# A change to a kernel

A Trainium2 kernel in raw Bass. Each change is traced through the code before it is run; then its result is given, and at the end why.

## The inputs

From the reference program:

~~~python
D_MODEL = 2048
BATCH = 1
SEQ = 512
DEPTH = 1
DEC_BATCH = 8
DEC_SEQ = 8
PAST_LEN = 4096
PAGE_SIZE = 128
D_PLE = 256
NORM_EPS = 1e-6
M_WIDTH = D_MODEL // 2
M_HEADS = 4
M_DH = M_WIDTH // M_HEADS
M_CONV = 4
M_CHUNK = 64
A_WIDTH = D_MODEL - M_WIDTH
A_HEADS = 16
A_DH = A_WIDTH // A_HEADS
A_KV = 4
A_GROUP = A_HEADS // A_KV
CMP_STRIDE = 16
CMP_LEN = 2 * CMP_STRIDE
CMP_HID = 64
SLC_BLK = 64
SLC_TOPN = 16
WINDOW = 512
Q_BLOCK = 128
KV_WIDTH = 6 * A_KV * A_DH
IN_SIZES = (M_WIDTH, M_WIDTH, M_WIDTH, M_HEADS, M_HEADS, A_WIDTH, KV_WIDTH, 3 * A_HEADS, A_WIDTH)
D_IN = sum(IN_SIZES)
SPLIT_AT = tuple(int(v) for v in np.cumsum(IN_SIZES)[:-1])
kernel_name = "hymba_mlstm_nsa_decoder_step"
~~~

The reference program's inputs, by name, type and shape:

~~~text
x_prompt: float32 [1, 512, 2048]
x_sample: float32 [8, 8, 2048]
cache_nsa_kv: float32 [1, 320, 128, 4, 4, 64]
cache_win_kv: float32 [1, 8, 512, 2, 4, 64]
state_mlstm_C: float32 [1, 8, 4, 256, 256]
state_mlstm_n: float32 [1, 8, 4, 256]
state_mlstm_m: float32 [1, 8, 4]
state_mlstm_conv: float32 [1, 8, 3, 1024]
page_table: int32 [8, 32]
p_prompt: float32 [1, 1, 512, 256]
p_sample: float32 [1, 8, 8, 256]
norm_w: float32 [1, 2048]
w_in: float32 [1, 2048, 6712]
m_conv_w: float32 [1, 4, 1024]
m_conv_b: float32 [1, 1024]
m_wq: float32 [1, 4, 256, 256]
m_wk: float32 [1, 4, 256, 256]
m_wv: float32 [1, 4, 256, 256]
m_b_i: float32 [1, 4]
m_b_f: float32 [1, 4]
m_norm_w: float32 [1, 4, 256]
a_q_norm: float32 [1, 64]
a_k_norm: float32 [1, 3, 64]
cmp_pe: float32 [1, 2, 32, 64]
cmp_w1: float32 [1, 2, 32, 64, 64]
cmp_w2: float32 [1, 2, 64, 64]
w_out: float32 [1, 2048, 2048]
ple_proj: float32 [1, 256, 2048]
ple_norm: float32 [1, 2048]
ple_gate: float32 [1, 2048, 2048]
~~~

## The kernel

This version passes the check below. Parts that the changes do not touch are left out, as marked.

~~~python
from contextlib import ExitStack
import numpy as np
import concourse.bass as bass
from concourse import mybir
F32 = mybir.dt.float32
F32R = mybir.dt.float32r
I32 = mybir.dt.int32
BF16 = mybir.dt.bfloat16
ALU = mybir.AluOpType
ACT = mybir.ActivationFunctionType
AX = mybir.AxisListType.X
P = 128
# ... lines 13 to 16 left out
TS = 8
# ... lines 18 to 25 left out
MH, MD, MW = 4, 256, 1024
CONV = 4
AH, AD, KV = 16, 64, 4
GRP = AH // KV
AW = 1024
SEG, CLEN = 16, 32
BLK, TOPN = 64, 16
WIN = 512
CH = 512
# ... lines 35 to 38 left out
NCMP_P = TP // SEG - 1
NCMP_S = PAST // SEG - 1
NBLK = PAST // BLK + 1
# ... lines 42 to 49 left out
UNITS_EARLY = 18
class Chain:
    def __init__(self, eng, sem, base=0):
        self.eng, self.sem, self.base, self.n = eng, sem, base, 0
    def __call__(self, ins):
        self.n += 1
        ins.then_inc(self.sem, 1)
        self.eng.wait_ge(self.sem, self.base + self.n)
class Semaphores:
    def __init__(self, nc):
        self.nc, self.stack, self.nums = nc, ExitStack(), []
    def __enter__(self):
        return self
    def __call__(self, name):
        handle = self.stack.enter_context(self.nc.semaphore(name))
        self.nums.append(handle.num)
        return handle
    def __exit__(self, *failed):
        if not any(failed):
            nums = sorted(self.nums)
            starts = [n for n in nums if n - 1 not in nums]
            for start in starts:
                end = next(n for n in range(start, max(nums) + 2) if n not in nums)
                self.nc.all_engine_barrier(sems_to_clear=range(start, end))
        self.stack.close()
# ... lines 75 to 83 left out
    return sum(1 for kind, _ in ITEMS[:j + 1] if kind in kinds)
def project_in(nc, B, a, o):
    HALF, HK, RING = T // 2, KD // 2, 3
    STORED = ("cmp", "key", "val", "u", "az")
    halved = lambda ap: ap.rearrange("p (x t) -> p x t", x=2)
    with Semaphores(nc) as sem, ExitStack() as ctx:
        sb = lambda n, s, d=F32: ctx.enter_context(nc.sbuf_tensor(n, s, d, side="right"))
        ps = lambda n, s: ctx.enter_context(nc.psum_tensor(n, s, F32))
# ... lines 92 to 95 left out
        sq, rk, rstd = sb("p_square", [P, T]), sb("p_rk", [P, T]), sb("p_rstd", [P, T])
# ... lines 97 to 105 left out
        mm = ps("mm", [P, 3, 2, CH])
# ... lines 107 to 119 left out
        act_step, dve_step = sem("p_act_step"), sem("p_dve_step")
        block = ctx.enter_context(nc.Block())
        SMALL = 11
        @block.sync
        def _(sp):
# ... lines 125 to 179 left out
        def _(pe):
# ... lines 181 to 236 left out
        def _(act):
# ... lines 238 to 253 left out
            def first(j):
                kind, n = ITEMS[j]
                src = stg[:, j % 3, :]
                if kind == "cmp":
                    act.wait_ge(evac, j + 1)
                    cc, gp = n // 2, n % 2
# ... lines 260 to 285 left out
            def second(j):
# ... lines 287 to 337 left out
        def _(dve):
# ... lines 339 to 383 left out
            def convolve(j):
# ... lines 385 to 387 left out
                prompt, sample = c[:, 0:TP], c[:, TP:T].rearrange("p (b x) -> p b x", x=TS)
# ... lines 389 to 398 left out
            def second(j):
# ... lines 400 to 422 left out
            def first(j):
# ... lines 424 to 479 left out
        def _(pool):
            step = Chain(pool, pool_step)
            g = nc.gpsimd
            step(g.memset(B.ident[:], 0.0))
            step(g.affine_select(out=B.ident[:], in_=B.ident[:], compare_op=ALU.not_equal, fill=1.0, base=0,
                                 pattern=[[-1, P]], channel_multiplier=1))
            g.iota(row[:], pattern=[[0, 1]], base=0, channel_multiplier=1)
            g.iota(col32, pattern=[[1, 32]], base=0, channel_multiplier=0, allow_small_or_imprecise_dtypes=True)
            g.iota(col128, pattern=[[1, P]], base=0, channel_multiplier=0)
            g.iota(part[:], pattern=[[0, 1]], base=0, channel_multiplier=1,
                   allow_small_or_imprecise_dtypes=True).then_inc(iotas, 1)
            step(g.memset(B.causal[:], 0.0))
            step(g.affine_select(out=B.causal[:], in_=B.causal[:], compare_op=ALU.is_ge, fill=NEG, base=0,
                                 pattern=[[-1, P]], channel_multiplier=1))
            step(g.memset(B.cmpmask[:], 0.0))
            g.affine_select(out=B.cmpmask[:], in_=B.cmpmask[:], compare_op=ALU.is_ge, fill=NEG, base=-(CLEN - 1),
                            pattern=[[P, 4], [-SEG, 32]], channel_multiplier=1).then_inc(ident_ready, 1)
            pool.wait_ge(ident_ready, 1)
            g.tensor_copy(B.ident16[:], B.ident[:])
            g.memset(B.upad[:, :, 0:CONV - 1], 0.0)
            pool.wait_ge(small_in, 16 * SMALL)
            g.tensor_copy(B.upad[:, :, PADW:].rearrange("p f (b x) -> p f b x", x=SPAD)[:, :, :, 0:CONV - 1], hist[:]).then_inc(padded, 1)
def mlstm_units():
    first = lambda h: [("q", h, 0), ("q", h, 1), ("k", h, 0), ("k", h, 1)]
# ... lines 504 to 523 left out
def mlstm_heads(nc, B, a, o):
# ... lines 525 to 527 left out
    units, number, by_act, by_dve = mlstm_units()
    WCOL = [0, TP, 2 * TP - P, 3 * TP - 3 * P]
    with Semaphores(nc) as sem, ExitStack() as ctx:
        sb = lambda n, s, d=F32, side=None: ctx.enter_context(nc.sbuf_tensor(n, s, d, side=side))
        ps = lambda n, s: ctx.enter_context(nc.psum_tensor(n, s, F32))
# ... lines 533 to 559 left out
        pj = ps("m_pj", [P, RING, CH])
        st = ps("m_st", [P, 2, CH])
        nm = ps("m_nm", [P, 2, CH])
# ... lines 563 to 569 stand in the diff
        ends = lambda r: r[:, TP:T].rearrange("p (b t) -> p b t", t=TS)
        w_in = B.head_w_in
# ... lines 572 to 577 left out
        pj_done, pj_act, pj_dve, qs_done, qs_read = sem("pj_done"), sem("pj_act"), sem("pj_dve"), sem("qs_done"), sem("qs_read")
        arg_ready, e_ready, e_masked = sem("arg_ready"), sem("e_ready"), sem("e_masked")
# ... lines 580 to 585 stand in the diff
        @block.sync
        def _(sp):
            def weights(h):
                if h >= MH:
                    return
                if h >= 2:
                    sp.wait_ge(pj_done, number["va", h - 1, 1] + 1)
# ... lines 593 to 615 left out
            sp.wait_ge(u_packed, 1)
            sp.dma_start(o["conv_fm"], last_u[:].rearrange("p f j -> p (f j)")).then_inc(stored, 16)
            sp.wait_ge(rows_ready, 1)
            sp.dma_start(o["m_rows"], rm).then_inc(stored, 16)
            for h in range(MH):
                if h == MH - 1:
                    sp.wait_ge(pj_done, number["va", h, 1] + 1)
                    sp.dma_start(B.cw1, a["cmp_w1"]).then_inc(B.cw_in, 16)
                for own in ((slice(0, NB),) if h < MH - 1 else (slice(0, 4), slice(4, NB))):
                    sp.wait_ge(pj_dve, by_dve["cs", h, 2 * own.stop - 1])
                    sp.dma_start(o["state_sample"][h][:, own], state[:, h % 2, own]).then_inc(state_out[h % 2], 16)
                sp.wait_ge(pj_act, by_act["cp", h, 1])
                sp.dma_start(o["state_prompt"][h], cst[:]).then_inc(stored, 16)
                gates(h + 1)
                weights(h + 2)
                states(h + 2)
                sp.wait_ge(cat_ready, 3 * h + 3)
                sp.dma_start(B.cat_dram[2 * h:2 * h + 2].rearrange("k p t -> p k t"), hcat).then_inc(stored, 16)
            sp.wait_ge(stored, 16 * (2 + 2 * MH))
            for i in range(2):
                sp.wait_ge(state_out[i], 16 * MH // 2 + (16 if i == (MH - 1) % 2 else 0))
        @block.tensor
        def _(pe):
            mm, tp = nc.tensor.matmul, nc.tensor.transpose
            def bank(u):
                r = number[u]
# ... lines 642 to 648 left out
            def keys_queries(h, behind):
                pe.wait_ge(w_in[h % 2], 16 * (h // 2 + 1))
                pe.wait_ge(ch_in[h % 2], 16 * (h // 2 + 1))
                for i, kind in enumerate(("q", "k")):
                    for dt in range(2):
# ... lines 654 to 656 left out
                        last.then_inc(pj_done, 1)
# ... lines 658 to 720 left out
            def from_state(h):
# ... lines 722 to 730 left out
                last.then_inc(pj_done, 1)
            def numerators(h):
                pe.wait_ge(ones_ready, 1)
                pe.wait_ge(pj_act, by_act["v", h, 4])
                for j in range(5):
                    s = 5 * h + j
                    pe.wait_ge(st_used, s + 1)
# ... lines 738 to 747 left out
            def memories(h, which):
                for i in which:
                    b, dt = i // 2, i % 2
                    rows, x = slice(32 * (b % 4), 32 * (b % 4) + 32), b // 4
                    if i == 0:
                        pe.wait_ge(pj_dve, max(by_dve["ta", h, 1], by_dve["va", h, 1]))
                    mm(bank(("cs", h, i))[:, 0:MD2], ks[rows, x, dt * P:(dt + 1) * P], vs[rows, x, :],
                       start=True, stop=True).then_inc(pj_done, 1)
            def prompt_memory(h):
                for dt in range(2):
                    out = bank(("cp", h, dt))
# ... lines 759 to 764 stand in the diff
                    pe.wait_ge(h_ready, 5 * h + t + 1)
                    if t in (2, 4):
                        pe.wait_ge(cat_ready, 3 * h + t // 2)
                    for dt in range(2):
                        last = tp(ht[:, t % 2, dt, 0:n], hv[0:n, t, dt * P:(dt + 1) * P], B.ident[0:n, 0:n])
# ... lines 770 to 775 left out
            for t, (t0, n) in enumerate(TILES):
                for i, r in enumerate((gg, rm, rw)):
                    last = tp(pcol[0:n, t, i, :], r[:, t0:t0 + n], B.ident[0:MH, 0:MH])
            last = tp(pcol[0:TSA, 4, 3, :], rdec, B.ident[0:MH, 0:MH])
            for x in range(2):
                last = tp(pcola[:, x, :], rwq[:, x * P:(x + 1) * P], B.ident[0:MH, 0:MH])
# ... lines 782 to 785 left out
            for h in range(MH):
# ... lines 787 to 789 left out
                    keys_queries(h + 1, True)
                else:
# ... lines 792 to 797 stand in the diff
                    spread_out(h + 1)
# ... lines 799 to 815 stand in the diff
            step = Chain(act, act_step)
            def done(u):
                act.wait_ge(pj_done, number[u] + 1)
                return pj[:, number[u] % RING, :]
            def keys_queries(h):
                if h >= 1:
# ... lines 822 to 824 left out
                    act.wait_ge(pj_done, number["ta", h - 1, 1] + 1)
                for dst, kind, sc in ((qh, "q", 1.0), (kh, "k", 1.0 / 16)):
                    for dt in range(2):
                        s_.activation(dst[:, dt, 0:TP], done((kind, h, dt)), ACT.Copy, scale=sc).then_inc(pj_act, 1)
# ... lines 829 to 835 left out
            def values(h):
                for t, (t0, n) in enumerate(TILES):
                    src = done(("v", h, t))
                    s_.activation(vh[0:n, t, 0:MD], src[0:n, 0:MD], ACT.Copy).then_inc(pj_act, 1)
            def keys_high(h):
                if h >= 1:
                    act.wait_ge(pj_done, number["cs", h - 1, 2 * NB - 1] + 1)
                for x in range(2):
                    s_.activation(ks[:, x, :], done(("ta", h, x))[:, 0:MD], ACT.Copy, scale=cola[:, 1, x, h:h + 1]).then_inc(ks_high, 1)
            def values_high(h):
                if h >= 1:
                    act.wait_ge(pj_done, number["cs", h - 1, 2 * NB - 1] + 1)
                for x in range(2):
                    s_.activation(vs[:, x, 0:MD], done(("va", h, x))[:, 0:MD], ACT.Copy, scale=signs[:, 2:3]).then_inc(vs_high, 1)
# ... lines 850 to 854 left out
            def featured(h, i):
                act.wait_ge(turned, 3 * h + i + 1)
                if i < 2:
                    dst = hcat[:, :, 2 * i * P:(2 * i + 2) * P].rearrange("p x (t c) -> p t x c", t=2)
                    s_.activation(dst, ht[:], ACT.Copy).then_inc(cat_ready, 1)
                else:
                    s_.activation(hcat[:, :, TP:T], ht[:, 0, :, 0:TSA], ACT.Copy).then_inc(cat_ready, 1)
            def weights(h):
                for i in range(5):
                    act.wait_ge(arg_ready, 5 * h + i + 1)
                    x = weights_of(i) if i < 4 else wgts[:]
                    s_.activation(x, x, ACT.Exp, scale=-1.0).then_inc(e_ready, 1)
            act.wait_ge(gates_biased, 1)
            s_.activation(gf, B.grow[32:32 + MH, :], ACT.Copy).then_inc(moved, 1)
            act.wait_ge(abs_ready, 1)
            step(s_.activation(gneg, gneg, ACT.Exp, scale=-1.0))
            s_.activation(gneg, gneg, ACT.Ln, bias=1.0).then_inc(ln_ready, 1)
# ... lines 872 to 879 left out
            s_.activation(cols[0:TSA, 4, 1, :], pcol[0:TSA, 4, 1, :], ACT.Exp, scale=-1.0)
            s_.activation(cols[:, 0:4, 2, :], pcol[:, 0:4, 2, :], ACT.Exp)
            s_.activation(cola[:, 0], pcola, ACT.Exp)
            s_.activation(cols[0:TSA, 4, 2:4, :], pcol[0:TSA, 4, 2:4, :], ACT.Exp).then_inc(cols_ready, 1)
# ... lines 884 to 887 left out
            for h in range(MH):
                src = done(("I", h, 0))
                if h >= 1:
                    act.wait_ge(hv_ready, 5 * h)
                s_.activation(inter[:], src[0:TSA, 0:MD1], ACT.Copy, scale=cols[0:TSA, 4, 3, h:h + 1]).then_inc(pj_act, 1)
# ... lines 893 to 900 stand in the diff
                    ms = hms[0:n, h, j:j + 1]
# ... lines 902 to 907 stand in the diff
                        act.wait_ge(stored, 16 * (2 + 2 * h))
                    s_.activation(cst[:, dt, :], src[:, 0:MD1], ACT.Copy).then_inc(pj_act, 1)
                if h + 1 < MH:
                    spread_in(h + 1)
                    values(h + 1)
# ... lines 913 to 929 stand in the diff
            g = nc.gpsimd
            def sample_u(h):
                if h >= 1:
                    pool.wait_ge(pj_done, number["va", h - 1, 1] + 1)
                for kt in range(2):
                    src = B.upad[:, 2 * h + kt, PADW:].rearrange("p (b x) -> p b x", x=SPAD)[:, :, CONV - 1:SPAD]
                    g.tensor_copy(us[:, kt, :].rearrange("p (b x) -> p b x", x=TS), src)
                    last = g.tensor_copy(quads(usq[:, kt, :]), src.unsqueeze(2).to_broadcast([P, NB, 4, TS]))
                last.then_inc(us_ready, 1)
            def keys_spread(h):
                pool.wait_ge(qs_read, h + 1)
                if h >= 1:
                    pool.wait_ge(pj_done, number["ta", h - 1, 1] + 1)
# ... lines 943 to 989 left out
        def _(dve):
# ... lines 991 to 1021 left out
            def values_low(h):
                for x in range(2):
                    src = done(("va", h, x))
                    dve.wait_ge(vs_high, 2 * h + x + 1)
                    v.scalar_tensor_tensor(vs[:, x, 0:MD], src[:, 0:MD], part[:, 2:3], vs[:, x, 0:MD].bitcast(F32), ALU.mult,
                                           ALU.add).then_inc(pj_dve, 1)
            def weighted_scores(h):
                for i in range(5):
                    s = 5 * h + i
                    if i < 4:
# ... lines 1032 to 1034 left out
                        v.tensor_tensor(x, st[:, s % 2, 0:TP - i * P], x, ALU.mult).then_inc(st_used, 1)
                    else:
# ... lines 1037 to 1039 left out
                        v.tensor_tensor(wgts[:], st[0:TSA, s % 2, 0:TSA], wgts[:], ALU.mult).then_inc(st_used, 1)
# ... lines 1041 to 1045 left out
            def outputs(h):
# ... lines 1047 to 1049 left out
                for j in range(5):
# ... lines 1051 to 1054 left out
                    if j == 4:
                        dve.wait_ge(pj_act, by_act["I", h, 0])
                        step(v.tensor_tensor(nums[:], num, inter[:], ALU.add))
# ... lines 1058 to 1060 left out
                    step(v.tensor_tensor(den, num[:, MD:MD1], den, ALU.max))
                    step(v.reciprocal(den, den))
# ... lines 1063 to 1069 stand in the diff
                    src = done(("cs", h, i))
                    v.scalar_tensor_tensor(state[:, h % 2, b, dt, :], state[:, h % 2, b, dt, :], decbc[:, h, b:b + 1],
                                           src[:, 0:MD1], ALU.mult, ALU.add).then_inc(pj_dve, 1)
            v.tensor_scalar(B.grow[0:64, :], B.grow[0:64, :], B.bif[0:64, 0:1], None, ALU.add).then_inc(gates_biased, 1)
# ... lines 1074 to 1112 left out
            for h in range(MH):
                weighted_scores(h)
                dve.wait_ge(state_in[h % 2], 16 * (h // 2 + 1))
# ... lines 1116 to 1130 stand in the diff
    numbers = [sp.value_load(B.ptab[0:1, u * UP + i:u * UP + i + 1], min_val=0, max_val=a["pages"].shape[0] - 1) for i in range(UP)]
    for i, page in enumerate(numbers):
        sp.dma_start(B.comp[:, (u % 2) * UP + i, :], a["pages"][bass.ds(page, 1), :, 0:CH].rearrange("x p c -> p (x c)")).then_inc(
            B.comp_in[u % 2], 16)
# ... lines 1135 to 1143 left out
    last = nc.tensor.matmul(pH[half_unit % len(pH)][:], B.cw1[:, x, k, :], B.comp[:, slot:slot + UP, k * 64 + x * 32:k * 64 + x * 32 + 32],
                            start=k == 0, stop=k == 7)
    if k == 7:
        last.then_inc(B.h_done, 1)
def hidden_split(nc, act, B, pH, half_unit):
# ... lines 1149 to 1154 left out
    nc.scalar.activation(B.hid[rows, c, q * UC:(q + 1) * UC], pH[half_unit % len(pH)][0:64, :], ACT.Copy)
    nc.scalar.activation(B.htmp[rows, u % 2, :], pH[half_unit % len(pH)][64:128, :], ACT.Copy).then_inc(B.h_split, 1)
def hidden_added(nc, dve, B, u):
    c, q = divmod(u, NPG // UP)
    lost = 0 if q else KV
# ... lines 1160 to 1230 stand in the diff
    NF = AH // 2
    duos = [(f, y, qt) for f in range(NF) for y in range(2) for qt in range(4)]
# ... lines 1233 to 1235 left out
    with Semaphores(nc) as sem, ExitStack() as ctx:
        sb = lambda n, s, d=F32: ctx.enter_context(nc.sbuf_tensor(n, s, d))
        ps = lambda n, s: ctx.enter_context(nc.psum_tensor(n, s, F32))
        pc, pcT = sb("a_pc", [P, KV, 4 * GRP, 32]), sb("a_pcT", [P, KV, TP])
        cmx, csum = sb("a_cmax", [P, KV, 4 * GRP]), sb("a_csum", [P, KV, 4 * GRP])
# ... lines 1241 to 1243 left out
        pS, pT, pO = ps("a_pS", [P, 2, 2, CH]), ps("a_pT2", [P, 2, CH]), ps("a_pO", [P, CH])
        pH = [ps("a_pH", [P, UC])]
# ... lines 1246 to 1248 left out
        s_done, max_ready, p_ready, recip, scaled, t_done = (sem(n) for n in (
            "a_s", "a_max", "a_prob", "a_recip", "a_scaled", "a_t"))
        t_copied, o_done, out_ready = sem("a_copied"), sem("a_o"), sem("a_out")
        dve_step = sem("a_dve")
        block = ctx.enter_context(nc.Block())
# ... lines 1254 to 1260 stand in the diff
            def gate(f):
                if f >= NAZ:
                    pool.wait_ge(out_ready, f - NAZ + 1)
                pool.dma_start(az[:, f % NAZ, :], B.az_dram[f, :, 0:TP]).then_inc(az_in[f % NAZ], 16)
            for f in range(NAZ):
                gate(f)
            for f in range(NF):
                if f < NF - 1:
                    pool.wait_ge(out_ready, f + 1)
                    pool.dma_start(B.cat_dram[8 + f, :, 0:TP], cat[:, f % 2, :]).then_inc(stored[f % 2], 16)
                if f + NAZ < NF:
                    gate(f + NAZ)
        @block.tensor
        def _(pe):
            mm, tp = nc.tensor.matmul, nc.tensor.transpose
# ... lines 1276 to 1361 left out
        def _(act):
# ... lines 1363 to 1406 left out
        def _(dve):
# ... lines 1408 to 1436 left out
            def scale(d):
# ... lines 1438 to 1477 left out
def attend_samples(nc, B, a, o):
    NC, NQ, QP = NCMP_S, PAST // CH, NPG // 4
    NH, PARTS = KV * NC, NQ + 1
    with Semaphores(nc) as sem, ExitStack() as ctx:
        sb = lambda n, s, d=F32: ctx.enter_context(nc.sbuf_tensor(n, s, d))
        ps = lambda n, s: ctx.enter_context(nc.psum_tensor(n, s, F32))
        kvp = sb("s_kv", [P, NPG, CH])
        wnd, cw2 = sb("s_wnd", [P, 2 * 2 * WIN]), sb("s_cw2", [P, P])
        SC = sb("s_scores", [P, PAST + TSA])
        sig = sb("s_sigmoid", [P, KV * PAST // SEG])
        hidg = sb("s_hidg", [P, KV, NC + 1])
        kcn, kcms = sb("s_kcn", [P, 2, KV * AD]), sb("s_kcms", [P, 2 * KV])
        kcT, vc = sb("s_kcT", [P, 2, 256]), sb("s_vc", [P, 2, KV * AD])
        probT = sb("s_probT", [P, 2, 4, P])
        pgp, imp, top = sb("s_pgp", [32, 264]), sb("s_imp", [32, 72]), sb("s_top", [32, 2, 8])
        bias = sb("s_bias", [P, NBLK])
# ... lines 1494 to 1500 left out
        csq = SC[:, 3072:3584]
# ... lines 1502 to 1504 left out
        gate = sig[:, 0:NH]
# ... lines 1506 to 1517 left out
        ss_done, sc_evac, mx_ready, p_ready, t_done, t_copied, pv_done = (sem(n) for n in (
            "s_ss", "s_sce", "s_mxr", "s_p", "s_t", "s_tc", "s_pv"))
        sig_ready, hid_ready, kv_done, kc_copied, ms_ready, rstd_ready, kcn_ready, kt_done, kcT_ready = (
            sem(n) for n in ("s_sig", "s_hid", "s_kvd", "s_kcc", "s_ms", "s_rstd", "s_kcnr", "s_kt", "s_kcTr"))
        x_ready, xa_done, out_ready = sem("s_x"), sem("s_xa"), sem("s_outr")
        act_step, dve_step, pool_step = sem("s_act_step"), sem("s_dve_step"), sem("s_pool_step")
        block = ctx.enter_context(nc.Block())
# ... lines 1525 to 1527 left out
        def _(sp):
            sp.dma_start(wnd[:], a["win_pages"][0]).then_inc(wnd_in, 16)
            load_unit(sp, B, a, UNITS_EARLY + 1)
            load_kv(sp, 0, 0)
            load_kv(sp, 0, 2)
            for b in range(NB):
                u = UNITS_EARLY + 2 + 2 * b
                if u < NU:
                    load_unit(sp, B, a, u)
                if b + 1 < NB:
                    sp.wait_ge(wo_done, b + 1)
                    sp.dma_start(wnd[:], a["win_pages"][b + 1]).then_inc(wnd_in, 16)
                if u + 1 < NU:
                    load_unit(sp, B, a, u + 1)
                if b + 1 < NB:
                    sp.wait_ge(pv_done, PARTS * b + 2)
                    load_kv(sp, b + 1, 0)
                    sp.wait_ge(pv_done, PARTS * b + 6)
                    load_kv(sp, b + 1, 2)
            sp.wait_ge(hid_ready, NB)
            for i, n in enumerate((64, 48, 16)):
                sp.wait_ge(B.cat_stored[i], n)
            w_out = a["w_out"].rearrange("(k p) n -> p k n", p=P)
            for ks in (slice(0, KD // 2), slice(KD // 2, KD)):
                sp.dma_start(B.w_raw0[:, ks, :], w_out[:, ks, 0:2 * P]).then_inc(B.w_first, 16)
            for i in range(4):
                n = T if i < 2 else TP
                sp.dma_start(B.feat[:, 4 * i:4 * i + 4, 0:n], B.cat_dram[4 * i:4 * i + 4, :, 0:n].rearrange("k p t -> p k t")).then_inc(B.cat_in[i], 16)
        @block.tensor
        def _(pe):
            mm, tp = nc.tensor.matmul, nc.tensor.transpose
# ... lines 1559 to 1713 left out
        def _(act):
            s_ = nc.scalar
            step = Chain(act, act_step)
            def split(b, i):
# ... lines 1718 to 1732 left out
            for b in range(NB):
# ... lines 1734 to 1751 left out
                s_.activation(kcT[:, :, 0:NC], pS[:, 0, :].rearrange("p (g n) -> p g n", g=2)[:, :, 0:NC], ACT.Copy,
                              scale=B.knwc[:, 2:3]).then_inc(kcT_ready, 1)
# ... lines 1754 to 1779 left out
        def _(dve):
# ... lines 1781 to 1907 left out
        def _(pool):
            step = Chain(pool, pool_step)
            g = nc.gpsimd
            step(g.memset(mine[:], 1.0))
            step(g.affine_select(out=mine[:], in_=mine[:], compare_op=ALU.is_ge, fill=0.0, base=0, pattern=[[-TS, NB]], channel_multiplier=1))
            g.affine_select(out=mine[:], in_=mine[:], compare_op=ALU.is_ge, fill=0.0, base=TS - 1, pattern=[[TS, NB]],
                            channel_multiplier=-1).then_inc(mine_ready, 1)
            load_kv(pool, 0, 1)
            load_kv(pool, 0, 3)
            pool.dma_start(az[:], B.az_dram[:, :, TP:T].rearrange("f p t -> p f t")).then_inc(az_in, 16)
            for b in range(NB - 1):
                pool.wait_ge(pv_done, PARTS * b + 4)
                load_kv(pool, b + 1, 1)
                pool.wait_ge(pv_done, PARTS * (b + 1))
                load_kv(pool, b + 1, 3)
# ... lines 1923 to 1926 left out
def project_out(nc, B, a, o):
    HALF, WCH = T // 2, 2 * P
    NC = D // WCH
    halves = [slice(0, HALF), slice(HALF, T)]
    with Semaphores(nc) as sem, ExitStack() as ctx:
        sb = lambda n, s, d=F32: ctx.enter_context(nc.sbuf_tensor(n, s, d))
        ps = lambda n, s: ctx.enter_context(nc.psum_tensor(n, s, F32))
# ... lines 1934 to 1940 left out
        sq, total, rstd = (B.region[:, i * T:(i + 1) * T] for i in range(3))
        gate = B.region[:, 3 * T:5 * T].rearrange("p (s t) -> p s t", s=2)
        mm, pp, tr = ps("o_mm", [P, 2, 2, CH]), ps("o_pp", [P, 2, CH]), ps("o_tr", [P, 2, CH])
# ... lines 1944 to 1947 left out
        squared, summed, ssq_done, rstd_ready = sem("o_squared"), sem("o_summed"), sem("o_ssq_done"), sem("o_rstd_ready")
# ... lines 1949 to 1951 left out
        act_step, dve_step = sem("o_act"), sem("o_dve")
        block = ctx.enter_context(nc.Block())
        w_view = [a[name].rearrange("(k p) n -> p k n", p=P) for name in ("w_out", "ple_gate")]
        proj_view = a["ple_proj"].rearrange("(k p) n -> p k n", p=P)
        halved = lambda ap: ap.rearrange("p (x t) -> p x t", x=2)
# ... lines 1957 to 1960 left out
        def _(sp):
            def load(c):
                w, n = divmod(c, NC)
                if c >= 2:
                    sp.wait_ge(wlo_done, tiles_done(2 * c - 2))
                for ks in (slice(0, KD // 2), slice(KD // 2, KD)):
                    sp.dma_start(raw[c % 2][:, ks, :], w_view[w][:, ks, n * WCH:(n + 1) * WCH]).then_inc(w_in[c % 2], 16)
                if w == 1:
                    sp.wait_ge(mm_done, 2 * c - 4)
                    sp.dma_start(proj[:, n % 3], proj_view[:, :, n * WCH:(n + 1) * WCH]).then_inc(proj_in[n % 3], 16)
            def store(j):
                rows, first = slice(j * P, (j + 1) * P), 0
                if j == KD - 1:
                    first = HALF
                    sp.wait_ge(y_ready, KD)
                    sp.dma_start(o["y_prompt"][rows, 0:HALF], h[:, j, 0:HALF]).then_inc(stored, 16)
                sp.wait_ge(y_ready, j + 1 if j < KD - 1 else KD + 1)
                sp.dma_start(o["y_prompt"][rows, first:TP], h[:, j, first:TP]).then_inc(stored, 16)
                sp.dma_start(o["y_sample"][j * P:(j + 1) * P, :], h[:, j, TP:T]).then_inc(stored, 16)
            load(1)
            sp.dma_start(pfm, a["p_fm"]).then_inc(p_in, 16)
            for i in range(4):
                sp.wait_ge(lo_done, 4 * i + 4)
                sp.dma_start(h[:, quarter(i), :], a["x_fm"][:, quarter(i), :]).then_inc(x_in[i], 16)
            for c in range(2, 2 * NC):
                load(c)
                if c - NC >= 3:
                    store(2 * (c - NC) - 6)
                    store(2 * (c - NC) - 5)
            for j in range(KD - 6, KD):
                store(j)
            sp.wait_ge(stored, 32 * KD + 16)
        @block.tensor
        def _(pe):
# ... lines 1995 to 2051 left out
        def _(act):
# ... lines 2053 to 2111 left out
        def _(dve):
# ... lines 2113 to 2171 left out
        def _(pool):
            for j in range(KD):
                pool.wait_ge(squared, j + 1)
                if j == 0:
                    nc.gpsimd.tensor_copy(total[:], sq[:]).then_inc(summed, 1)
                else:
                    pool.wait_ge(summed, j)
                    nc.gpsimd.tensor_tensor(total[:], total[:], sq[:], ALU.add).then_inc(summed, 1)
def slot_outs(units, slot, outdma, u, nstg):
    return sum(1 for v in outdma if v <= u and slot[v] % nstg == slot[u] % nstg)
def step_kernel(nc, a, o):
    ctx = ExitStack()
    with ctx:
        B = Buffers()
        sb = lambda n, s, d=F32: ctx.enter_context(nc.sbuf_tensor(n, s, d))
        B.ones = sb("ones", [P, P])
        B.eps = sb("eps", [P, 1])
        B.plenw = sb("plenw", [P, KD])
        mixers = ctx.enter_context(ExitStack())
        mix = lambda n, s, d=F32: mixers.enter_context(nc.sbuf_tensor(n, s, d))
        B.ident = mix("ident", [P, P])
        B.fold = mix("fold", [P, 32])
        B.unfold = mix("unfold", [32, P])
        B.winmask = mix("winmask", [P, TS])
        B.row_tf = mix("row_tf", [P, 1])
        B.col8 = mix("col8", [P, TS])
        B.normw = mix("normw", [P, KD])
        B.convw = mix("convw", [P, 8, CONV])
        B.convb = mix("convb", [P, 8])
        B.qnw = mix("qnw", [P, 1])
        B.knwc = mix("knwc", [P, 3])
        B.knw = mix("knw", [P, 3 * AD])
        B.cw2 = mix("cw2", [P, AD])
        B.bif = mix("bif", [P, 1])
        B.m0 = mix("m0_row", [MH, NB])
        B.ptab = mix("ptab", [1, NB * NPG], I32)
        B.hbias, B.hbias_neg = mix("hbias", [P, 1]), mix("hbias_neg", [P, 1])
        B.qblk = mix("qblk", [P, 2, NB, 64])
        B.ksel_new = mix("ksel_new", [P, 2, TSA])
        B.kwin_new = mix("kwin_new", [P, 2, TSA])
        B.vsel_new = mix("vsel_new", [TSA, KV * AD])
        B.vwin_new = mix("vwin_new", [TSA, KV * AD])
        B.gsig = mix("gsig", [P, 5, 3 * AH])
        B.region = ctx.enter_context(nc.sbuf_tensor("region", [P, 24 * P], F32, side="right"))
        B.in_raw = B.region[:].rearrange("p (r k c) -> p r k c", r=3, k=KD // 2)
        B.head_w = B.region[:].rearrange("p (x i k c) -> p x i k c", x=2, i=3, k=2)
        B.cw1 = B.region[:, 0:16 * P].rearrange("p (x k c) -> p x k c", x=2, k=8)
        B.row_sum, B.row_max = (B.region[:, (16 + i) * P:(17 + i) * P].rearrange("p (d g) -> p d g", g=2) for i in range(2))
        B.cpe = mix("cmp_pe_in", [P, 2, 2, 8])
        B.head_w_in = [ctx.enter_context(nc.semaphore(f"head_w_in{i}")) for i in range(2)]
        B.cw_in = ctx.enter_context(nc.semaphore("cw_in"))
        B.win_kept = ctx.enter_context(nc.semaphore("win_kept"))
        B.comp_in = [ctx.enter_context(nc.semaphore(f"comp_in{i}")) for i in range(2)]
        B.cat_stored = [ctx.enter_context(nc.semaphore(f"cat_stored{i}")) for i in range(3)]
        B.cat_in = [ctx.enter_context(nc.semaphore(f"cat_in{i}")) for i in range(4)]
        B.w_first = ctx.enter_context(nc.semaphore("w_first"))
        B.h_done, B.h_split, B.h_sum = (ctx.enter_context(nc.semaphore(n)) for n in ("h_done", "h_split", "h_sum"))
        B.cat_dram = nc.dram_tensor("cat_scratch", (KD, P, T), F32, kind="Internal").ap()
        B.gates_dram = nc.dram_tensor("gates_scratch", (2, T, MW), F32, kind="Internal").ap()
        B.ch_dram = nc.dram_tensor("conv_scratch", (8, P, T), F32, kind="Internal").ap()
        B.az_dram = nc.dram_tensor("az_scratch", (8, P, T), F32, kind="Internal").ap()
        with ExitStack() as prompt:
            hold = lambda c, n, s, d=F32: c.enter_context(nc.sbuf_tensor(n, s, d))
            B.causal, B.ident16 = hold(prompt, "causal", [P, P], BF16), hold(prompt, "ident16", [P, P], BF16)
            B.cmpmask = hold(prompt, "cmpmask", [P, 4, 32])
            land = hold(prompt, "landing", [P, KD * T])
            B.xraw = land[:, 0:KD * T].rearrange("p (k t) -> p k t", k=KD)
            B.qT = land[:, 0:8 * TP].rearrange("p (h t) -> p h t", h=8)
            B.ksel, B.kwin = hold(prompt, "ksel", [P, 2, T]), hold(prompt, "kwin", [P, 2, T])
            B.cmpin = land[:, 8 * TP:12 * TP].rearrange("p (t c) -> p t c", t=4)
# ... lines 2242 to 2248 stand in the diff
                project_in(nc, B, a, o)
                mlstm_heads(nc, B, a, o)
            B.wide = ctx.enter_context(nc.sbuf_tensor("wide", [P, NPG * CH], F32, side="right"))
# ... lines 2252 to 2265 stand in the diff
        project_out(nc, B, a, o)
def lay_out(i):
# ... lines 2268 to 2322 left out
def kernel(**inputs):
# ... lines 2324 to 2337 left out
    prompt, sample = out["state_prompt"].transpose(0, 2, 1, 3), out["state_sample"].transpose(2, 0, 3, 1, 4)
# ... lines 2339 to 2343 left out
~~~

## The check

Each version is built for the chip and then run in the instruction-level simulator with its race detector on. The run must end, and the outputs must be finite and agree with the reference within bounds. A version can fail by a data race, a semaphore race, a deadlock, NaN or inf, wrong values, a read of memory that it has not written, or a refusal by the build. The simulator fills memory that was never written with NaN and refuses most reads of bytes that still belong to an earlier tile.

## Change 1, to the kernel above

~~~diff
--- before.py
+++ after.py
@@ -563,7 +563,15 @@
         ht = ps("m_ht", [P, 2, 2, P])
         pcol, pb = ht[:].rearrange("p x y c -> p (x y c)")[:, 0:80].rearrange("p (t w h) -> p t w h", t=5, w=4), st
         pbias, ph = st[:, 0, 0:4].rearrange("p (c x) -> p c x", c=2), st[:, 1, 0:2 * P].rearrange("p (c n) -> p c n", c=2)
+        pk, pv = st[0:32, 0, 2 * P:4 * P], st[:, 1, 2 * P:4 * P]
+        pt = st[:, 0, P:P + 64].rearrange("p (x n) -> p x n", x=2)
         halves = sb("cp_bias_halves", [P, 2])
+        NC = NCMP_P
+        first, second = B.cmpin[:, 0, 0:P], B.cmpin[:, 0, P:2 * P]
+        hid, gate = B.cmpin[:, 0, 2 * P:2 * P + 4 * NC], B.cmpin[:, 0, 3 * P:3 * P + 4 * NC]
+        hidg = B.cmpin[:, 1, 0:KV * NC].rearrange("p (g n) -> p g n", g=KV)
+        kf, csq = (x.rearrange("p (g d) -> p g d", g=KV) for x in (B.cmpin[0:NC, 0, 0:2 * P], B.cmpin[0:NC, 1, P:3 * P]))
+        cms = B.cmpin[0:NC, 1, 448:448 + KV]
         pcola = ht[:].rearrange("p x y c -> p (x y c)")[:, 80:88].rearrange("p (x h) -> p x h", x=2)
         quads = lambda r: r.rearrange("p (b m t) -> p b m t", m=4, t=TS)
         four = lambda r: r.rearrange("p (b t) -> p b t", t=TS).unsqueeze(2).to_broadcast([r.shape[0], NB, 4, TS])
@@ -580,6 +588,8 @@
         qz_ready, st_done, st_used, nm_done = (sem(n) for n in ("qz_ready", "st_done", "st_used", "nm_done"))
         signed, cola_ready, ks_high, vs_high = (sem(n) for n in ("m_signed", "m_cola_ready", "m_ks_high", "m_vs_high"))
         khq_ready, biased, halved, hid_done = (sem(n) for n in ("m_khq_ready", "cp_biased", "cp_bias_halved", "cp_hid_done"))
+        split, summed_up, exp_done, hid_ready, kv_done, ms_ready, rstd_ready, k_ready, t_done = (sem(n) for n in (
+            "cp_split", "cp_summed", "cp_exp", "cp_hid_ready", "cp_kv", "cp_ms_ready", "cp_rstd", "cp_kready", "cp_t"))
         hv_ready, rms_ready, h_ready, turned, cat_ready = (sem(n) for n in ("hv_ready", "rms_ready", "h_ready", "m_turned", "m_cat"))
         dve_step, act_step, pool_step = sem("m_dve"), sem("m_act"), sem("m_pool")
         block = ctx.enter_context(nc.Block())
@@ -759,6 +769,25 @@
                     for i in range(4):
                         last = mm(out[:, 0:MD1], kw[:, i, dt * P:(dt + 1) * P], vh[:, i, :], start=i == 0, stop=i == 3)
                     last.then_inc(pj_done, 1)
+            def compressed_bias():
+                pe.wait_ge(B.cw_in, 32)
+                pe.wait_ge(st_used, 5 * MH)
+                for c in range(2):
+                    for k in range(8):
+                        last = mm(pbias[:, c, :], B.cw1[:, c, k, :], B.cpe[:, c, :, k], start=k == 0, stop=k == 7)
+                last.then_inc(biased, 1)
+            def compressed_hidden(c):
+                for k in range(8):
+                    last = mm(ph[:, c, :], B.cw1[:, c, k, :], B.cmpin[:, :, k * 64 + c * 32:k * 64 + c * 32 + 32], start=k == 0, stop=k == 7)
+                last.then_inc(hid_done, 1)
+            def compressed_kv():
+                pe.wait_ge(hid_ready, 1)
+                for g in range(KV):
+                    mm(pk[0:NC, g * AD:(g + 1) * AD], hidg[0:64, g, :], B.cw2[0:64, :], start=True, stop=True)
+                for j in range(GRP):
+                    for g in range(KV):
+                        last = mm(pv[32 * j:32 * j + NC, g * AD:(g + 1) * AD], hidg[64:128, g, :], B.cw2[64:128, :], start=True, stop=True)
+                last.then_inc(kv_done, 1)
             def features(h, i):
                 for t in (2 * i, 2 * i + 1)[:5 - 2 * i]:
                     n = TILES[t][1]
@@ -792,6 +821,10 @@
                     for i in range(3):
                         features(h - 1, i)
                         memories(h, range(5 * i, 5 * i + (5 if i < 2 else 6)))
+                        if i == 0:
+                            compressed_bias()
+                        else:
+                            compressed_hidden(i - 1)
                 numerators(h)
                 prompt_memory(h)
                 if h + 1 < MH:
@@ -799,17 +832,13 @@
                     values(h + 1)
                     values_stacked(h + 1)
                     keys_turned(h + 1)
-            pe.wait_ge(B.cw_in, 32)
-            for c in range(2):
-                for k in range(8):
-                    last = mm(pbias[:, c, :], B.cw1[:, c, k, :], B.cpe[:, c, :, k], start=k == 0, stop=k == 7)
-            last.then_inc(biased, 1)
+            compressed_kv()
             for i in range(3):
                 features(MH - 1, i)
-            for c in range(2):
-                for k in range(8):
-                    last = mm(ph[:, c, :], B.cw1[:, c, k, :], B.cmpin[:, :, k * 64 + c * 32:k * 64 + c * 32 + 32], start=k == 0, stop=k == 7)
-            last.then_inc(hid_done, 1)
+            pe.wait_ge(k_ready, 1)
+            for gp in range(2):
+                last = tp(pt[:, gp, 0:NC], kf[:, 2 * gp:2 * gp + 2, :].rearrange("p x d -> p (x d)"), B.ident[0:NC, 0:NC])
+            last.then_inc(t_done, 1)
         @block.scalar
         def _(act):
             s_ = nc.scalar
@@ -893,8 +922,18 @@
                 if h + 1 < MH:
                     keys_queries(h + 1)
                 else:
-                    for i in range(3):
-                        featured(h - 1, i)
+                    featured(h - 1, 0)
+                    act.wait_ge(biased, 1)
+                    for c in range(2):
+                        for x in range(2):
+                            last = s_.activation(halves[64 * c:64 * c + 64, x:x + 1], pbias[64 * x:64 * x + 64, c, x:x + 1], ACT.Copy)
+                    last.then_inc(halved, 1)
+                    featured(h - 1, 1)
+                    featured(h - 1, 2)
+                    act.wait_ge(hid_done, 2)
+                    for c in range(2):
+                        s_.activation(first[64 * c:64 * c + 64, :], ph[0:64, c, :], ACT.Copy)
+                        s_.activation(second[64 * c:64 * c + 64, :], ph[64:128, c, :], ACT.Copy).then_inc(split, 1)
                 for j in range(5):
                     n = TILES[j][1]
                     act.wait_ge(hv_ready, 5 * h + j + 1)
@@ -902,6 +941,9 @@
                     step(s_.activation(hsq[0:n, :], hv[0:n, j, :], ACT.Square, accum_out=ms))
                     step(s_.activation(ms, ms, ACT.Ln, bias=B.eps[0:n, 0:1], scale=1.0 / MD))
                     s_.activation(ms, ms, ACT.Exp, scale=-0.5).then_inc(rms_ready, 1)
+                    if h == MH - 1 and j == 0:
+                        act.wait_ge(summed_up, 1)
+                        s_.activation(gate, hid, ACT.Exp, bias=B.hbias_neg[:, 0:1], scale=-1.0).then_inc(exp_done, 1)
                 for dt in range(2):
                     src = done(("cp", h, dt))
                     if dt == 0 and h >= 1:
@@ -913,17 +955,13 @@
                     weights(h + 1)
                     values_high(h + 1)
                     keys_high(h + 1)
-            act.wait_ge(biased, 1)
-            for c in range(2):
-                for x in range(2):
-                    last = s_.activation(halves[64 * c:64 * c + 64, x:x + 1], pbias[64 * x:64 * x + 64, c, x:x + 1], ACT.Copy)
-            last.then_inc(halved, 1)
             for i in range(3):
                 featured(MH - 1, i)
-            act.wait_ge(hid_done, 1)
-            for c in range(2):
-                s_.activation(B.cmp_first[64 * c:64 * c + 64, :], ph[0:64, c, :], ACT.Copy)
-                s_.activation(B.cmp_second[64 * c:64 * c + 64, :], ph[64:128, c, :], ACT.Copy)
+            act.wait_ge(ms_ready, 1)
+            step(s_.activation(cms, cms, ACT.Ln, bias=B.eps[0:NC, 0:1], scale=1.0 / AD))
+            s_.activation(cms, cms, ACT.Exp, scale=-0.5).then_inc(rstd_ready, 1)
+            act.wait_ge(t_done, 1)
+            s_.activation(B.kcT[:, :, 0:NC], pt[:, :, 0:NC], ACT.Copy)
         @block.gpsimd
         def _(pool):
             step = Chain(pool, pool_step)
@@ -1063,7 +1101,32 @@
                     v.scalar_tensor_tensor(hv[0:n, j, :], num[:, 0:MD], den, sgo[0:n, j, :], ALU.mult, ALU.mult).then_inc(hv_ready, 1)
                     if j >= 1:
                         gated(h, j - 1)
+                    if h == MH - 1 and j == 1:
+                        compressed_gate()
                 gated(h, 4)
+            def compressed_sum():
+                dve.wait_ge(halved, 1)
+                step(v.tensor_tensor(B.hbias[:], halves[:, 0:1], halves[:, 1:2], ALU.add))
+                v.tensor_scalar(B.hbias_neg[:], B.hbias[:], -1.0, None, ALU.mult)
+                dve.wait_ge(split, 2)
+                v.tensor_tensor(hid, first[:, 0:4 * NC], second[:, 4:4 * NC + 4], ALU.add).then_inc(summed_up, 1)
+                v.memset(B.vblk.rearrange("p g a d -> p (g a d)"), 0.0)
+            def compressed_gate():
+                dve.wait_ge(exp_done, 1)
+                step(v.tensor_scalar(gate, gate, 1.0, None, ALU.add))
+                step(v.reciprocal(gate, gate))
+                v.scalar_tensor_tensor(hidg.rearrange("p g n -> p n g"), hid.rearrange("p (n g) -> p n g", g=KV), B.hbias[:, 0:1],
+                                       gate.rearrange("p (n g) -> p n g", g=KV), ALU.add, ALU.mult).then_inc(hid_ready, 1)
+            def compressed_keys():
+                dve.wait_ge(kv_done, 1)
+                step(v.tensor_copy(kf, pk[0:NC, :].rearrange("p (g d) -> p g d", g=KV)))
+                step(v.tensor_tensor(csq, kf, kf, ALU.mult))
+                v.tensor_reduce(cms, csq, AX, ALU.add).then_inc(ms_ready, 1)
+                for j in range(GRP):
+                    v.tensor_copy(B.vblk[32 * j:32 * j + NC, :, j, :], pv[32 * j:32 * j + NC, :].rearrange("p (g d) -> p g d", g=KV))
+                dve.wait_ge(rstd_ready, 1)
+                step(v.tensor_tensor(kf, kf, cms.unsqueeze(2).to_broadcast([NC, KV, AD]), ALU.mult))
+                v.tensor_tensor(kf, kf, B.knw[0:NC, 0:AD].unsqueeze(1).to_broadcast([NC, KV, AD]), ALU.mult).then_inc(k_ready, 1)
             def memories(h):
                 for i in range(2 * NB):
                     b, dt = i // 2, i % 2
@@ -1116,15 +1179,15 @@
                 memories(h)
                 if h + 1 < MH:
                     sample_queries(h + 1)
+                else:
+                    compressed_sum()
                 outputs(h)
                 if h + 1 < MH:
                     dve.wait_ge(spread_used, h + 2)
                     arguments(h + 1)
                     values_low(h + 1)
                     weighted_keys(h + 1)
-            dve.wait_ge(halved, 1)
-            step(v.tensor_tensor(B.hbias[:], halves[:, 0:1], halves[:, 1:2], ALU.add))
-            v.tensor_scalar(B.hbias_neg[:], B.hbias[:], -1.0, None, ALU.mult)
+            compressed_keys()
 def load_unit(sp, B, a, u):
     if u >= 2:
         sp.wait_ge(B.h_done, 2 * (u - 1))
@@ -1160,71 +1223,6 @@
     dve.wait_ge(B.h_split, 2 * u + 2)
     x = B.hid[:, c, q * UC - KV + lost:(q + 1) * UC - KV]
     nc.vector.tensor_tensor(x, x, B.htmp[:, u % 2, lost:UC], ALU.add).then_inc(B.h_sum, 1)
-def compress_prompt(nc, B, a):
-    NC = NCMP_P
-    with Semaphores(nc) as sem, ExitStack() as ctx:
-        sb = lambda n, s, d=F32: ctx.enter_context(nc.sbuf_tensor(n, s, d))
-        ps = lambda n, s: ctx.enter_context(nc.psum_tensor(n, s, F32))
-        first, second = B.cmp_first, B.cmp_second
-        hid, gate = sb("cp_hid", [P, 4 * NC]), sb("cp_gate", [P, 4 * NC])
-        hidg = sb("cp_hidg", [P, KV, NC])
-        sq, ms = sb("cp_sq", [32, KV, AD]), sb("cp_ms", [32, KV])
-        kf = sb("cp_kf", [32, KV, AD])
-        pk, pv, pt = ps("cp_pk", [32, KV * AD]), ps("cp_pv", [P, KV * AD]), ps("cp_pt", [P, 2, 32])
-        summed_up, exp_done, hid_ready = (sem(n) for n in ("cp_summed", "cp_exp", "cp_hid_ready"))
-        kv_done, ms_ready, rstd_ready, k_ready, t_done = (sem(n) for n in ("cp_kv", "cp_ms_ready", "cp_rstd", "cp_kready", "cp_t"))
-        dve_step, act_step = sem("cp_dve"), sem("cp_act")
-        block = ctx.enter_context(nc.Block())
-        @block.sync
-        def _(sp):
-            load_unit(sp, B, a, 0)
-            load_unit(sp, B, a, 1)
-        @block.tensor
-        def _(pe):
-            pe.wait_ge(hid_ready, 1)
-            for g in range(KV):
-                nc.tensor.matmul(pk[0:NC, g * AD:(g + 1) * AD], hidg[0:64, g, :], B.cw2[0:64, :], start=True, stop=True)
-            for j in range(GRP):
-                for g in range(KV):
-                    last = nc.tensor.matmul(pv[32 * j:32 * j + NC, g * AD:(g + 1) * AD], hidg[64:128, g, :], B.cw2[64:128, :],
-                                            start=True, stop=True)
-            last.then_inc(kv_done, 1)
-            pe.wait_ge(k_ready, 1)
-            for gp in range(2):
-                last = nc.tensor.transpose(pt[:, gp, 0:NC], kf[0:NC, 2 * gp:2 * gp + 2, :].rearrange("p x d -> p (x d)"), B.ident[0:NC, 0:NC])
-            last.then_inc(t_done, 1)
-        @block.scalar
-        def _(act):
-            s_ = nc.scalar
-            step = Chain(act, act_step)
-            act.wait_ge(summed_up, 1)
-            s_.activation(gate[:], hid[:], ACT.Exp, bias=B.hbias_neg[:, 0:1], scale=-1.0).then_inc(exp_done, 1)
-            act.wait_ge(ms_ready, 1)
-            step(s_.activation(ms[0:NC, :], ms[0:NC, :], ACT.Ln, bias=B.eps[0:NC, 0:1], scale=1.0 / AD))
-            s_.activation(ms[0:NC, :], ms[0:NC, :], ACT.Exp, scale=-0.5).then_inc(rstd_ready, 1)
-            act.wait_ge(t_done, 1)
-            s_.activation(B.kcT[:, :, 0:NC], pt[:, :, 0:NC], ACT.Copy)
-        @block.vector
-        def _(dve):
-            v = nc.vector
-            step = Chain(dve, dve_step)
-            step(v.memset(B.vblk[:].rearrange("p g a d -> p (g a d)"), 0.0))
-            v.tensor_tensor(hid[:], first[:, 0:4 * NC], second[:, 4:4 * NC + 4], ALU.add).then_inc(summed_up, 1)
-            dve.wait_ge(exp_done, 1)
-            step(v.tensor_scalar(gate[:], gate[:], 1.0, None, ALU.add))
-            step(v.reciprocal(gate[:], gate[:]))
-            v.scalar_tensor_tensor(hidg[:].rearrange("p g n -> p n g"), hid[:].rearrange("p (n g) -> p n g", g=KV), B.hbias[:, 0:1],
-                                   gate[:].rearrange("p (n g) -> p n g", g=KV), ALU.add, ALU.mult).then_inc(hid_ready, 1)
-            dve.wait_ge(kv_done, 1)
-            kn = kf[0:NC]
-            step(v.tensor_copy(kn, pk[0:NC, :].rearrange("p (g d) -> p g d", g=KV)))
-            step(v.tensor_tensor(sq[0:NC], kn, kn, ALU.mult))
-            v.tensor_reduce(ms[0:NC, :], sq[0:NC], AX, ALU.add).then_inc(ms_ready, 1)
-            for j in range(GRP):
-                v.tensor_copy(B.vblk[32 * j:32 * j + NC, :, j, :], pv[32 * j:32 * j + NC, :].rearrange("p (g d) -> p g d", g=KV))
-            dve.wait_ge(rstd_ready, 1)
-            step(v.tensor_tensor(kn, kn, ms[0:NC, :].unsqueeze(2).to_broadcast([NC, KV, AD]), ALU.mult))
-            v.tensor_tensor(kn, kn, B.knw[0:NC, 0:AD].unsqueeze(1).to_broadcast([NC, KV, AD]), ALU.mult).then_inc(k_ready, 1)
 def attend_prompt(nc, B, a, o):
     assert TP // BLK <= TOPN and TP <= WIN
     NC = NCMP_P
@@ -1254,7 +1252,7 @@
         head = lambda f, g2: (2 * (f // GRP) + g2, f % GRP)
         @block.sync
         def _(sp):
-            for u in range(2, UNITS_EARLY + 1):
+            for u in range(UNITS_EARLY + 1):
                 load_unit(sp, B, a, u)
         @block.gpsimd
         def _(pool):
@@ -2242,7 +2240,8 @@
             B.vsel = land[:, 12 * TP:14 * TP].rearrange("p (t c) -> p t c", t=4)
             B.vwin = land[:, 14 * TP:16 * TP].rearrange("p (t c) -> p t c", t=4)
             B.spare = land[:, 16 * TP:18 * TP]
-            B.cmp_first, B.cmp_second = B.cmpin[:, 0, 0:P], B.cmpin[:, 0, P:2 * P]
+            B.kcT = B.cmpin[:, 1, 384:448].rearrange("p (x n) -> p x n", x=2)
+            B.vblk = B.cmpin[:, 2:4, :].rearrange("p t (a d) -> p (t a) d", d=AD).rearrange("p (g a) d -> p g a d", g=KV)
             with ExitStack() as mixer:
                 B.upad = hold(mixer, "upad", [P, 8, PADW + NB * SPAD])
                 B.grow = hold(mixer, "grow", [P, T])
@@ -2252,14 +2251,11 @@
             B.cat = mixers.enter_context(nc.sbuf_tensor("cat", [P, 2, TP], F32, side="right"))
             B.newmask = mixers.enter_context(nc.sbuf_tensor("newmask", [P, NB * (TSA + TS)], F32, side="right"))
             B.htmp = B.region[:, 18 * P:22 * P].rearrange("p (s c) -> p s c", s=2)
-            B.kcT = hold(prompt, "kcT", [P, 2, 32])
-            B.vblk = hold(prompt, "vblk", [P, KV, GRP, AD])
             B.comp = B.wide[:, 0:2 * UP * CH].rearrange("p (n c) -> p n c", c=CH)
             B.feat = B.wide[:, 0:KD * T].rearrange("p (k t) -> p k t", k=KD)
             B.w_raw0 = B.wide[:, KD * T:KD * T + 2 * KD * P].rearrange("p (k c) -> p k c", k=KD)
             B.rest = B.wide[:, KD * T + 2 * KD * P:]
             B.hid = B.wide[:, 2 * UP * CH:2 * UP * CH + NB * KV * PAST // SEG].rearrange("p (b c) -> p b c", b=NB)
-            compress_prompt(nc, B, a)
             attend_prompt(nc, B, a, o)
         attend_samples(nc, B, a, o)
         mixers.close()
~~~

### Trace

Step 1. Hunks in order.
- mlstm_heads buffers: `pk`, `pv`, `pt` become views of the two banks of `st`. `first`, `second`, `hid`, `gate`, `hidg`, `kf`, `csq`, `cms` become views of `B.cmpin`.
- Semaphores: nine more, from `cp_split` to `cp_t`.
- PE helpers: `compressed_bias` (waits `B.cw_in` 32 and `st_used` 5*MH), `compressed_hidden(c)`, `compressed_kv`.
- PE loop: at the last head, bias after `features(h-1, 0)` and memories 0..4, hidden halves after i = 1 and 2. The tail now holds `compressed_kv`, the features of head 3 and the transposes to `pt`.
- ACT: the last head's `else` now waits `biased` between `featured(h-1, 0)` and `featured(h-1, 1)`, then `hid_done` 2. An Exp comes after j = 0; the tail has Ln, Exp and the `B.kcT` copy.
- DVE: `compressed_sum`, `compressed_gate`, `compressed_keys`.
- `compress_prompt` goes; units 0 and 1 load in attend_prompt. `B.kcT` and `B.vblk` move into `B.cmpin`.

Step 2. Buffer overlap in `B.cmpin` [P, 4, 512]. Row 0: first 0:128, second 128:256, hid 256:380, gate 384:508. Row 1: hidg 0:124, csq 128:384, kcT 384:448, cms 448:452. Rows 2 and 3: vblk. `kf` reuses row 0, 0:256. Could a write land before the PE has read `cmpin` in `compressed_hidden`? ACT writes first and second after `act.wait_ge(hid_done, 2)`, so both halves are read. DVE's hid write and vblk memset come after `dve.wait_ge(split, 2)`, which follows that. `kf` is written after `kv_done`, after the sum has consumed first and second. These close.

Step 3. PSUM in `st`. `pbias` is bank 0 columns 0:4, `ph` bank 1 columns 0:256, `pk` bank 0 columns 256:512, `pv` bank 1 columns 256:512, `pt` bank 0 columns 128:192. `compressed_bias` waits `st_used` 20, the last of the 5 × 4 score reads by DVE. Does `pk`'s start flag meet an open group in bank 0? The bias groups are ended and ACT's reads of them precede `halved`, hence `hid_ready`, which `compressed_kv` waits for. The `ph` reads precede `split` and so `hid_ready` too. `pt` is written after `k_ready`, later than the stepped read of `pk`; DVE's `pv` copies are in the other bank. The Trainium skill's page on PSUM guards by bank and quadrant, and these orders satisfy that.

Step 4. Is the wait for `st_used` 20 reachable where the PE now sits? The 20th increment is in DVE's `weighted_scores(3)`, the first call of its last trip. Its exponentials come from ACT's `weights(3)`, at the end of ACT's trip h = 2. Neither printed line needs anything the PE issues after the bias. The lines where the PE issues the scores of head 3 are left out, but memory 3 of head 3 already needs a ring bank that DVE frees after `weighted_scores(3)`. This wait is met.

Step 5. The other wait: `pe.wait_ge(B.cw_in, 32)`. Who supplies the increments? The printed load of the weights is in sync's loop: `if h == MH - 1:`, `sp.wait_ge(pj_done, number["va", h, 1] + 1)`, `sp.dma_start(B.cw1, a["cmp_w1"]).then_inc(B.cw_in, 16)`. The other 16 come from a line left out. Since the passing code reads `B.cw1` after 32, 32 has to include this DMA. So sync must enter trip h = 3 before `compressed_bias` can run.

Step 6. What does sync need to leave trip h = 2? Its body ends `sp.wait_ge(cat_ready, 3 * h + 3)`, which for h = 2 is 9. `cat_ready` rises once per `featured(h, i)`: head 0 gives 1..3, head 1 gives 4..6, head 2 gives 7..9. The PE's own wait `cat_ready, 3 * h + t // 2` counts the same way. So 9 comes from `featured(2, 2)`.

Step 7. Where does ACT issue `featured(2, 2)`? In its last trip, h = 3, in the `else`: `featured(h - 1, 0)`, then `act.wait_ge(biased, 1)`, the copies into `halves`, then `featured(h - 1, 1)` and `featured(h - 1, 2)`. Trips h < 3 take `keys_queries(h + 1)`; its middle lines are left out, but could they issue head 2's features? `featured(2, i)` waits `turned` 7 to 9, and the PE's `features(2, i)` are in its own last-trip branch, which the printed code shows. They cannot come earlier.

Step 8. The state by hand. The PE does `features(2, 0)`, giving `turned` 7, then memories 0..4, then stops at `cw_in` 32 with the value at most 16. ACT does `featured(2, 0)`, making `cat_ready` 7, then stops at `biased` 1, which only `compressed_bias` raises. Sync, in trip h = 2, stops at `cat_ready` 9 with the value 7. Each needs the next: PE needs sync, sync needs ACT, ACT needs the PE. Moreover `features(2, 1)` stands behind the bias on the PE, so `turned` 8 cannot arrive even without ACT's wait.

Step 9. Could sync be ahead, with the load issued sooner? The loop is in program order on one queue, and its lines are not in the diff. Before, the PE's `cw_in` wait and ACT's `biased` wait stood after the loop, when `featured(2, 2)` had already been issued, so sync could reach trip 3. The move takes that slack away.

Step 10. Remaining places, briefly. DVE's `compressed_sum` waits `halved` and `split`, both behind the same ACT stop, so DVE parks there after draining memories 0..4. The Exp after j = 0 waits `summed_up`, issued before `outputs(3)`; had the cycle been absent, that would close. Unit loads 0 and 1 in attend_prompt precede the first `h_done` wait at u = 2, so they close.

Step 11. Weighing. The buffer and bank reuse traced is ordered. The cycle `cw_in` → `cat_ready` 9 → `biased` → `cw_in` does not depend on the schedule, and it is met in the last head, before any new compressed value is computed. The forecast is that the run stops with PE, ACT and sync waiting on one another.

Verdict before the run: it deadlocks (chance of passing: 3 in 100).

### Result

The version deadlocked.

~~~text
DeadlockException: Deadlock detected!
simulate(): machine quiescent with 29 timeline(s) still parked — deadlock:
  core 0 I-7697: parked on SemWait { wait: SyncWait { sync_type: semaphore, id: 213, ant_name: Some("m_cat"), wait_mode: sem_ge_imm, wait_value: Some(9), wait_reg: None }, receive_overhead_ns: 0 }
  core 0 I-8398: parked on SemWait { wait: SyncWait { sync_type: semaphore, id: 102, ant_name: Some("cw_in"), wait_mode: sem_ge_imm, wait_value: Some(32), wait_reg: None }, receive_overhead_ns: 12 }
  core 0 I-8876: parked on SemWait { wait: SyncWait { sync_type: semaphore, id: 197, ant_name: Some("cp_biased"), wait_mode: sem_ge_imm, wait_value: Some(1), wait_reg: None }, receive_overhead_ns: 8 }
[cut]
~~~

## Trying a fix

Steps 5 to 8 found this fault: the message shows `m_cat` parked at 9, `cw_in` at 32 and `cp_biased` at 1. The repair must issue the `B.cw1` load before sync waits for `cat_ready` 9, still behind head 3's last `va` product.

~~~diff
--- before.py
+++ after.py
@@ -629,7 +629,4 @@
             sp.dma_start(o["m_rows"], rm).then_inc(stored, 16)
             for h in range(MH):
-                if h == MH - 1:
-                    sp.wait_ge(pj_done, number["va", h, 1] + 1)
-                    sp.dma_start(B.cw1, a["cmp_w1"]).then_inc(B.cw_in, 16)
                 for own in ((slice(0, NB),) if h < MH - 1 else (slice(0, 4), slice(4, NB))):
                     sp.wait_ge(pj_dve, by_dve["cs", h, 2 * own.stop - 1])
@@ -640,4 +637,7 @@
                 weights(h + 2)
                 states(h + 2)
+                if h == MH - 2:
+                    sp.wait_ge(pj_done, number["va", h + 1, 1] + 1)
+                    sp.dma_start(B.cw1, a["cmp_w1"]).then_inc(B.cw_in, 16)
                 sp.wait_ge(cat_ready, 3 * h + 3)
                 sp.dma_start(B.cat_dram[2 * h:2 * h + 2].rearrange("k p t -> p k t"), hcat).then_inc(stored, 16)
~~~

The PE issues `values_stacked(3)` at the end of its trip 2, so the moved wait is met without `cat_ready` 9; `weights(3)` in sync's trip 1 waits in the same way. The guard on the overwritten region stays the same `va` product. The risk is a left-out reader of that region which only `cat_ready` 9 ordered, or a race in the new views that the deadlock hid. Both look unlikely. Chance of passing: 82 in 100.

The patched version passed the check.

The run confirms that the moved load ends the deadlock and that nothing hidden behind it fails the check; the patched version was not run on a chip. It cures the fault: the load keeps its `va` wait, and the early bias and hidden products stay in place. That `values_stacked(3)` meets this wait is likely but rests on left-out lines. The cat store now stands behind the `va` wait, yet `features(2, 2)`, which it needs, comes in the PE's later trip.

## Why change 1 failed

The rule comes from the code: each queue stops at an unmet wait, so an increment issued behind that wait cannot serve the queue that would meet it. Before the change the PE's and ACT's waits stood after the head loop, so `cat_ready` reached its count first. The waits are in the kernel's instructions, so a chip would hang too (not run).

The trace in hindsight. Steps 5 to 8 decided it, and the run bears them out.

One false step. Step 10: "so DVE parks there after draining memories 0..4". DVE calls `compressed_sum` only after `memories(3)`, which takes 16 results; the PE has issued 5, so DVE stops inside `memories(3)` at the sixth and does not reach `halved`.

Step 5 rested on a left-out line for the other 16; the parked `cw_in` wait fits it, and the patched version could pass only with both loads counted. Step 4's reason, a ring bank that DVE frees, rested on left-out lines; the PE parked at `cw_in`, before its `st_used` wait, so only the passing run of the patched version bears that wait out in the simulator. No second fault showed.

To carry over. When a wait is moved earlier on one engine, follow the increment it needs back through the issuing queue's program order, and check that no wait ahead of that increment depends on work now behind the moved wait.
